# A change to a kernel

A Trainium2 kernel in raw Bass. Each change is traced through the code before it is run; then its result is given, and at the end why.

## The inputs

From the reference program:

~~~python
D_MODEL = 1024
BATCH = 1
SEQ = 256
DEPTH = 1
MEM_LEN = 256
EPS = 1e-6
D_FF = 2816
FFN_RES_WEIGHT = 0.5
CONV_A_WIDTH = D_MODEL
CONV_A_K = 3
SSM_D_INNER = 2 * D_MODEL
SSM_HEAD_DIM = 64
SSM_HEADS = SSM_D_INNER // SSM_HEAD_DIM
SSM_GROUPS = 4
SSM_STATE = 128
SSM_CONV_K = 4
SSM_CHUNK = 128
SSM_CONV_CH = SSM_D_INNER + 2 * SSM_GROUPS * SSM_STATE
XATTN_HEADS = 4
XATTN_HEAD_DIM = D_MODEL // XATTN_HEADS
XATTN_SCALE = 1.0 / math.sqrt(XATTN_HEAD_DIM)
IN_SIZES = (CONV_A_WIDTH, CONV_A_WIDTH, CONV_A_WIDTH,
            SSM_D_INNER, SSM_CONV_CH, SSM_HEADS,
            D_MODEL, D_MODEL)
D_IN_PROJ = sum(IN_SIZES)
IN_SPLITS = tuple(int(v) for v in np.cumsum(IN_SIZES)[:-1])
DEPTH_2 = 2
N_A_LAYERS = DEPTH_2 // 2
N_B_LAYERS = DEPTH_2 - N_A_LAYERS
GDN_HEADS = 6
GDN_DK = 128
GDN_DV = 128
GDN_QK_W = GDN_HEADS * GDN_DK
GDN_V_W = GDN_HEADS * GDN_DV
CONV_K = 4
CHUNK = 64
SWA_HEADS = 12
SWA_KV_HEADS = 2
SWA_DH = 64
SWA_GROUP = SWA_HEADS // SWA_KV_HEADS
def setup_inputs(seed=0):
    out = dict(first_inputs(seed))
    for name, value in second_inputs(seed + 1).items():
        if name != "x":
            out[name + "_2"] = value
    return out
def setup_inputs(seed=0):
    import zlib
    import numpy as np
    out = dict(_drawn_inputs(seed))
    spreads = {}
    factors = {'ffn1_norm': 3.738,
     'ssm_conv_b': 3.065,
     'ssm_d': 6.445,
     'ssm_norm': 4.315,
     'xattn_norm': 8.0,
     'mem_norm': 8.0,
     'ffn2_norm': 6.115,
     'ln_mix_2': 3.074,
     'ln_ffn_2': 2.882,
     'ln_mem_2': 8.0,
     'gdn_norm_2': 5.333,
     'swa_sinks_2': 43.401,
     'ln_kv_2': 8.0}
    for name, (base, spread) in spreads.items():
        noise = np.random.default_rng([zlib.crc32(name.encode()), seed]).standard_normal(out[name].shape)
        drawn = base * np.exp(spread * noise) if base else spread * noise
        out[name] = jnp.asarray(drawn.astype(out[name].dtype))
    for name, factor in factors.items():
        out[name] = (out[name] * factor).astype(out[name].dtype)
    return out
~~~

## The kernel

This version passes the check below. Parts that the changes do not touch are left out, as marked.

~~~python
from contextlib import ExitStack
import numpy as np
import concourse.bass as bass
from concourse import mybir
F32 = mybir.dt.float32
F32R = mybir.dt.float32r
I32 = mybir.dt.int32
ALU = mybir.AluOpType
ACT = mybir.ActivationFunctionType
AX = mybir.AxisListType
P = 128
S = 256
# ... lines 13 to 33 left out
ORDER = [
# ... lines 35 to 39 left out
    ("mem2k", 2, "row"), ("mem2v", 2, "pair"), ("ba", 1, "row"), ("qkv", 9, "row"),
# ... lines 41 to 45 left out
KIND = {name: kind for name, _, kind in ORDER}
# ... lines 47 to 71 left out
HEADS = {"xatt": ["x"] * 4, "matt0": ["m"] * 4, "att2": ["m"] * 4 + ["s"] * 12}
PER = {"xatt": 1, "matt0": 2, "att2": 2}
HEAD0 = {"xatt": 0, "matt0": 4, "att2": 8}
OUT0 = {"xatt": 0, "matt0": 4, "att2": 6}
ATT2 = [("R", 0), ("R", 1), ("T", 0), ("T", 1), ("T", 2), ("R", 2), ("O", 0), ("T", 3), ("T", 4), ("O", 1), ("T", 5), ("T", 6),
        ("R", 3), ("O", 2), ("T", 7), ("T", 8), ("O", 3), ("T", 9), ("T", 10), ("O", 4), ("T", 11), ("T", 12), ("O", 5),
        ("T", 13), ("T", 14), ("O", 6), ("T", 15), ("O", 7)]
# ... lines 79 to 85 stand in the diff
U0 = {}
_u = 0
# ... lines 88 to 93 stand in the diff
_p = 0
for _name, _n in [(g, 8) for g in GAINS] + [
        ("conv_a", 24), ("ssm_conv", 96), ("ssm_conv_b", 24), ("ssm_d", 16), ("ssm_norm", 16),
        ("dt_bias", 1), ("a_log", 1), ("gdn_conv", 72), ("gdn_norm", 1), ("gdn_dt_bias", 1),
        ("gdn_a_log", 1), ("sinks", 12), ("inv_freq", 1), ("eps", 1)]:
    PC[_name] = _p
# ... lines 100 to 108 left out
for _i, _name in enumerate(NORM):
    STAT[_name] = _i + 1
TURN = {n: i for i, n in enumerate([n for n in NORM if n != "final"])}
SPL = {n: i for i, n in enumerate(["ffn0", "mix", "xattn", "ffn1", "mix_a", "ffn2", "kv", "mix_b", "ffn3"])}
# ... lines 113 to 117 left out
XN = {n: i for i, n in enumerate(["mix", "xattn", "mix_a", "kv", "out"])}
def build(nc, x_in, mem_in, mem2_in, pos_in, w_in, par_in, ident_in, ones_in, tri_in, lvl_in, rope_in,
          band_in, out):
    ctx = ExitStack()
    with ctx:
        at = [(nc.sbuf_base + 31) // 32 * 32]
        names = [0]
        def place(name, shape, dt, kb):
            names[0] += 1
            return nc.alloc_sbuf_tensor_at(f"{name}_{names[0]}", shape, dt, offset=at[0] + int(kb * 1024))
# ... lines 128 to 133 left out
        HB = 88
        h_hi = place("h_hi", [P, FT, S], F32R, HB)
        h_lo = place("h_lo", [P, FT, S], F32R, HB + 22)
        WB = HB + 44
        CB = WB + 68
        ident = place("ident", [P, P], F32, CB)
        ones = place("ones", [P, P], F32, CB + 0.5)
        tri = place("tri", [P, 384], F32, CB + 1)
# ... lines 142 to 169 left out
        x_dt = place("x_dt", [P, 4, 2, 512], F32, HB)
        cbm = place("cbm", [P, 4, 384], F32, HB + 16)
        bc = [place("bc", [P, 4, S], F32, WB + 16 + 4 * i) for i in range(2)]
        dec = [place("dec", [P, 4, 384], F32, kb_) for kb_ in (HB + 38, WB + 56, WB + 62)]
# ... lines 174 to 183 left out
        qkv = place("qkv", [P, 18, S], F32, WB)
# ... lines 185 to 188 left out
        lt = place("lt", [P, 6, 384], F32, WB + 38)
        a_t = place("a_t", [P, 6, 384], F32, WB + 47)
        kb = place("kb", [P, 6, S], F32, HB + 12)
        l2sq = [place("l2sq", [P, 2, S], F32, WB + 20 + 2 * i) for i in range(4)]
        grow = [place("grow", [P, S], F32, HB + i) for i in range(7)]
        lrow = place("lrow", [P, S], F32, HB + 8)
        brow = place("brow", [P, S], F32, HB + 9)
        pick = place("pick", [P, 6, P], F32, HB + 18)
        ones_at = place("ones_at", [P, 76], F32, CB + 7.3125)
        ostat = place("ostat", [P, 3, 12], F32, CB + 7.625)
        iX = place("iX", [P, GS, P], F32, HB)
# ... lines 200 to 206 stand in the diff
        r1 = place("r1", [P, 6, P], F32, HB + 12)
        og = place("og", [P, 4, 3, P], F32, HB)
        osq = [place("osq", [P, 3, P], F32, HB + 15 + 1.5 * i) for i in range(2)]
        kz = place("kz", [P, 2, 2, S], F32, HB + 8)
        vz = place("vz", [P, 2, 2, 2, P], F32, HB + 12)
        mkz = place("mkz", [P, 4, S], F32, HB + 16)
        mvz = place("mvz", [P, 2, 4, P], F32, HB + 30)
# ... lines 214 to 223 left out
        bank = [ctx.enter_context(nc.psum_tensor(f"bank{i}", [P, 2, S], F32)) for i in range(8)]
# ... lines 225 to 235 left out
        unit_done, unit_free = sem("unit_done"), sem("unit_free")
        s0_done, acc_part, x_up, x_turned, x_in_done = sem("s0_done"), sem("acc_part"), sem("x_up"), sem("x_turned"), sem("x_in_done")
        n_sq, n_sd, n_rs, n_xn, n_t, n_hi, n_lo = [sem(f"norm_{s}") for s in ("sq", "sd", "rs", "xn", "t", "hi", "lo")]
        m_sq, m_sum, m_sd, m_rs, m_t, mem_hi, mem_lo = [sem(f"mem_{s}") for s in ("sq", "sum", "sd", "rs", "t", "hi", "lo")]
        for s in ("loaded_x0", "loaded_x1", "loaded_par", "loaded_const", "loaded_mem", "loaded_mem2", "loaded_lvl", "loaded_pos", "loaded_band",
                  "ffn_act", "ffn_t", "ffn_hi", "ffn_lo", "short_act", "short_cv", "conv_tap", "conv_first", "conv_act", "short_hi",
# ... lines 242 to 248 stand in the diff
        W = sems
        def bank_of(u):
            return bank[5 + u % 3]
        def done(stage, n=None):
            return P0[stage] + 2 * (NUM[stage] if n is None else n)
        def x_at(name, s):
            change = NORM[name][0]
            k = UPDATES.index(change)
            return 4 * k + (4 if s else 3 if KIND.get(change) == "proj" else 2)
        def stat_of(name, what):
            o = 6 * (STAT[name] % 2) + 2 * ("sum", "root", "rstd").index(what)
# ... lines 260 to 276 left out
        def att2_unit(what, i):
            return U0["att2"] + ATT2.index((what, i))
# ... lines 279 to 281 left out
        ROW_STEPS = ["alog", "abs", "exp", "one", "ln", "den", "rec", "ratio", "log1p", "tiny", "sum", "dt", "la", "ones", "scan"]
        GDN_STEPS = ["zero", "bias"] + ROW_STEPS + ["bexp", "bone", "brec"]
        def chain(eng, s, steps, name, make):
            i = steps.index(name)
# ... lines 286 to 288 left out
        def unit_of(stage, what, i):
            n = att_seq(len(HEADS[stage]), PER[stage]).index((what, i))
# ... lines 291 to 302 left out
        def flat(b):
            return b[:].rearrange("p a c -> p (a c)")
        def quads(b, n=4):
            return b[:].rearrange("p a (k c) -> p (a k) c", k=2)[:, 0:n, :]
# ... lines 307 to 310 left out
        def _(sp):
            for q, (c, h) in enumerate(PIECES):
# ... lines 313 to 321 left out
        @block.gpsimd
        def _(pool):
            def lows(a, n):
                for q in range(a, n):
                    pool.wait_ge(hi_made, q + 1)
# ... lines 327 to 332 stand in the diff
                for c in range(2):
                    nc.gpsimd.tensor_tensor(iE[i % 2][:, 6 * c:6 * c + 6, :], lt[:, :, 256 * c:256 * c + P],
                                            lvl[:, i:i + 1, :].to_broadcast([P, 6, P]), ALU.mult).then_inc(W["lev_p"], 1)
            level(1)
            for li, lev in enumerate(LEVELS[:-1]):
                if li < 4:
                    lows(P0["wo0"] + li, P0["wo0"] + li + 1)
                pool.wait_ge(unit_done, U0[f"inv{lev}"] + 3)
                level(li + 2)
            lows(P0["wo0"] + 4, NPIECE)
        @block.tensor
        def _(pe):
            mm = nc.tensor.matmul
            def row_stage(name, hi, lo, ready=None, tiles=2, sub=None, halves=(0, 1)):
                j0, n = sub or (0, NUM[name])
                for j in range(j0, j0 + n):
# ... lines 349 to 351 left out
                    elif G0[name] + j > 3:
                        pe.wait_ge(row_free, G0[name] + j - 3)
                    for h in halves:
                        q = P0[name] + 2 * j + h
                        pe.wait_ge(split_done, q + 1)
                        for t in range(tiles):
                            for k in range(4):
                                if ready and j == j0 and t == 0:
                                    ready(4 * h + k)
                                a = slice(k * S + t * P, k * S + t * P + P)
# ... lines 362 to 497 left out
            def start_unit(u):
                if u >= 3:
                    pe.wait_ge(unit_free, u - 2)
                return bank_of(u)
# ... lines 502 to 534 left out
            def attention(stage, q_of, k_of, v_of, probs, pt):
                heads, per, h0 = HEADS[stage], PER[stage], HEAD0[stage]
                def scores(i):
                    b = bank[i % 4]
                    if i >= 4:
                        pe.wait_ge(W["at_exp"], h0 + i - 3)
                    kind = heads[i]
# ... lines 542 to 554 left out
                for what, i in att_seq(len(heads), per):
                    b = start_unit(unit_of(stage, what, i))
                    if what == "T":
                        pe.wait_ge(W["at_p"], h0 + i + 1)
# ... lines 559 to 587 left out
            def x_turn(i):
                pe.wait_ge(W["conv_act"], 2 * i + 2)
# ... lines 590 to 635 left out
            pe.wait_ge(W["conv_act"], 12)
# ... lines 637 to 690 left out
            def gain_and_mem2():
                for n in range(2):
                    b = start_unit(U0["gfin"] + n)
                    pe.wait_ge(W["gain_diag"], 1)
                    for k in range(4):
                        m = mm(quads(b)[:, k, :], ones[:], gdiag[:, 4 * n + k, :], start=k == 0, stop=k == 3, skip_group_check=True)
                    m.then_inc(unit_done, 1)
                mem_sum(1, sq_main, bank[NB])
                pe.wait_ge(unit_free, U0["bacols"])
# ... lines 700 to 707 left out
            pe.wait_ge(W["picks"], 2)
            for j in range(9):
                row_stage("qkv", u_hi, u_lo, sub=(j, 1))
                if 2 <= j < 8:
                    n = j - 2
                    pe.wait_ge(W["gl_sq"], n + 1)
                    for t in range(2):
                        r = 2 * n + t + (26 if n >= 3 else 0)
                        m = mm(bank[NB][0:38, 0, :], ones_at[:, 37 - r:75 - r], l2sq[n % 4][:, t, :], start=r == 0, stop=r == 37)
                    m.then_inc(W["gl_sum"], 1)
# ... lines 718 to 724 stand in the diff
            pe.wait_ge(W["g_step"], len(GDN_STEPS))
            for c in range(2):
                m = nc.tensor.transpose(b[:, 0, 64 * c:64 * c + 38], grow[6][0:38, c * P:c * P + P], ident[0:38, 0:38])
            m.then_inc(unit_done, 1)
            pe.wait_ge(W["picks"], 3)
            spread("gc", 0, grow[6])
            spread("gc", 1, grow[6])
            row_stage("mq0", u_hi, u_lo, halves=(0,))
            pe.wait_ge(W["gl_rs"], 2)
            spread("gc", 2, grow[6])
            spread("kb", 0, brow)
            row_stage("mq0", u_hi, u_lo, halves=(1,))
            spread("kb", 1, brow)
            spread("kb", 2, brow)
            spread("kn", 0, lrow)
            def gate(j, h):
                g = G0["gz"] + j
# ... lines 742 to 778 stand in the diff
            pe.wait_ge(row_free, G0["gz"] + 2)
            for li, lev in enumerate(LEVELS):
                last = li == len(LEVELS) - 1
                for n in range(3):
                    b = start_unit(U0[f"inv{lev}"] + n)
                    pe.wait_ge(unit_free, U0[f"inv{lev}"] + n - 2)
                    pe.wait_ge(W["lev_p"], 2 * li + 2)
# ... lines 786 to 795 stand in the diff
                        if not last:
                            mm(b[:, s // 2, o], iY[:, 4 * n + s, :], iQ[:, 4 * n + s, :], start=True, stop=True)
# ... lines 798 to 803 stand in the diff
                    bb = b[:].rearrange("p a (k c) -> p (a k) c", k=2)
                    for h in range(3):
                        m = fn(bb[:, h, :], 3 * n + h)
                    m.then_inc(unit_done, 1)
            memory = attention("matt0", lambda i: [mq[64 * (i % 2):64 * (i % 2) + 64, i // 2, :]],
                               lambda i: [mk[0][64 * (i % 2):64 * (i % 2) + 64, i // 2, :]],
                               lambda i, mc, t: mv[0][:, mc, i * 64:i * 64 + 64], pr_m, pt_s)
            next(memory)
            six("v0", lambda o, h: mm(o, iY[:, h, :], vb[:, 0, h, :], start=True, stop=True))
            gate(2, 0)
            next(memory)
            pe.wait_ge(unit_free, U0["v0"] + 2)
            six("lv", lambda o, h: mm(o, lt[:, h, P:S], vn[0][:, h, :], start=True, stop=True))
            gate(2, 1)
            next(memory)
            pe.wait_ge(unit_free, U0["lv"] + 2)
            six("v1", lambda o, h: mm(o, iY[:, 6 + h, :], r1[:, h, :], start=True, stop=True))
# ... lines 821 to 823 left out
            for n in range(4):
                b = start_unit(U0["o"] + n)
                c, g = n // 2, n % 2
                for t in range(3):
                    h = 3 * g + t
                    m = mm(quads(b)[:, t, :], a_t[:, h, c * P:c * P + P], vn[0][:, h, :], start=True, stop=c == 0)
                    if c:
                        m = mm(quads(b)[:, t, :], a_t[:, h, S:384], vn[1][:, h, :], start=False, stop=True)
# ... lines 832 to 837 left out
            for n in range(4):
# ... lines 839 to 842 left out
                for t in range(3):
                    m = nc.tensor.transpose(quads(b)[:, t, :], og[:, n, t, :], ident[:])
# ... lines 845 to 893 left out
            def heads_out(o):
                b = start_unit(att2_unit("O", o))
                pe.wait_ge(unit_free, att2_unit("T", 2 * o + 1) + 1)
                for t in range(2):
                    h = 2 * o + t
                    for mc in range(2):
                        p0 = P if h >= 4 and mc else 0
# ... lines 901 to 960 left out
        def _(act):
# ... lines 962 to 1020 left out
            def ffn(f, early, before_down=None):
                name, norm = f"ffn{f}_up", f"ffn{f}"
                def gate(j, s):
                    r = 2 * j + s
                    if s:
                        act.wait_ge(piece_done, done(name, 2 * j + 2))
                    else:
                        act.wait_ge(s0_done, S0[name] + j + 1)
                    if j >= 2:
                        act.wait_ge(row_free, G0[name] + 2 * (j - 2) + s + 1)
                    fn(act_g[j % 2][:, s, :], bank[FB[r % 3]][:, 0, :], ACT.Silu,
                       scale=stat_of(norm, "rstd")[:, s:s + 1]).then_inc(W["ffn_act"], 1)
# ... lines 1033 to 1050 left out
            def attention(stage, scale, probs):
                heads, per, h0 = HEADS[stage], PER[stage], HEAD0[stage]
# ... lines 1053 to 1061 left out
                for i, kind in enumerate(heads):
                    act.wait_ge(W["at_max"], h0 + i + 1)
# ... lines 1064 to 1099 left out
            for p in range(2):
                a = P0["gate_a"] + 4 * p
                after(a + 1)
                for s in range(2):
# ... lines 1104 to 1107 left out
                    fn(y_a[:, s, 512 * p:512 * p + 512], flat(bank[(G0["gate_a"] + 2 * p + s) % 4]), ACT.Sigmoid).then_inc(row_free, 1)
# ... lines 1109 to 1124 left out
            def conv(stage, wname, bname, dst, k, n, then=lambda j: None):
# ... lines 1126 to 1136 left out
                def second(j):
                    act.wait_ge(row_free, G0[stage] + j + 1)
                    fn(dst[:, 2 * j:2 * j + 2, :], dst[:, 2 * j:2 * j + 2, :], ACT.Silu).then_inc(W["conv_act"], 1)
# ... lines 1140 to 1158 left out
            def evict(name, p, dst, what):
                for s in range(2):
# ... lines 1161 to 1164 left out
                    fn(dst[:, s, 512 * p:512 * p + 512], flat(bank[(G0[name] + 2 * p + s) % 4]), what).then_inc(row_free, 1)
            def bc_load(hg):
# ... lines 1167 to 1169 left out
                act.dma_start(bc[hg % 2][:].rearrange("p h s -> p (h s)"), src.to_broadcast([P, 4 * S])).then_inc(W[f"bc_landed{hg % 2}"], 16)
# ... lines 1171 to 1175 left out
            def y_square(g):
                for c in range(2):
                    i = 2 * g + c
                    act.wait_ge(W["y_gated"], i + 1)
                    fn(flat(y_bank(g, c)), z[:, c, 512 * g:512 * g + 512], ACT.Square, accum_out=ostat[:, 0, i:i + 1]).then_inc(W["g_sq"], 1)
# ... lines 1181 to 1238 left out
            def merged_hi(s):
                for d in range(2):
                    i = 2 * s + d
                    act.wait_ge(W["mg_t"], i + 1)
                    fn(four(u_hi, d, s), quads(bank[4 + i]), ACT.Copy).then_inc(W["m_hi"], 1)
# ... lines 1244 to 1270 left out
            def mem2_norm():
                mem_squares(1, sq_main)
                for n in range(2):
                    act.wait_ge(unit_done, U0["gfin"] + n + 1)
                    fn(gfin[:, 512 * n:512 * n + 512], flat(bank_of(U0["gfin"] + n)), ACT.Copy, scale=float(P)).then_inc(unit_free, 1)
# ... lines 1276 to 1296 left out
            def l2(j):
# ... lines 1298 to 1305 left out
                if 0 <= n < 6:
                    if n >= 4:
                        act.wait_ge(W["gl_sum"], n - 3)
                    act.wait_ge(W["conv_act"], 12 + n + 1)
                    fn(l2sq[n % 4][:], qkv[:, 2 * n:2 * n + 2, :], ACT.Square).then_inc(W["gl_sq"], 1)
                if j == 7:
                    act.wait_ge(W["gl_sum"], 6)
                    fn(lrow[0:38, :], bank[NB][0:38, 0, :], ACT.Sqrt, bias=col("eps", 0, 0, 38)).then_inc(W["gl_root"], 1)
# ... lines 1314 to 1318 left out
            def gate(j):
                act.wait_ge(piece_done, done("gz", j + 1))
                fn(gz[:, :, S * j:S * j + S], bank[(G0["gz"] + j) % 4 if j < 2 else NB][:], ACT.Silu).then_inc(row_free, 1)
            for n in range(3):
                act.wait_ge(W["gseg"], n + 1)
                fn(gdec[:, 2 * n:2 * n + 2, :], gdec[:, 2 * n:2 * n + 2, :], ACT.Exp).then_inc(W["gexp"], 1)
# ... lines 1325 to 1328 left out
            for li, lev in enumerate(LEVELS):
                for n in range(3):
                    u = U0[f"inv{lev}"] + n
                    act.wait_ge(unit_done, u + 1)
                    if li:
                        act.wait_ge(W["s_step"], 3 * (li - 1) + n + 1)
                    fn(iQ[:, 4 * n:4 * n + 4, :], bank_of(u)[:].rearrange("p a (k c) -> p (a k) c", k=2), ACT.Copy).then_inc(W["lev_q"], 1)
# ... lines 1336 to 1338 left out
            def o_square(n):
# ... lines 1340 to 1342 left out
                fn(osq[n % 2][:], quads(bank_of(U0["o"] + n), 3), ACT.Square).then_inc(W["go_sq"], 1)
# ... lines 1344 to 1355 left out
            for n in range(4):
                u, c, g = U0["on"] + n, n // 2, n % 2
                act.wait_ge(unit_done, u + 1)
                fn(u_hi[:, 3 * g:3 * g + 3, c * P:c * P + P], quads(bank_of(u), 3), ACT.Identity, scale=col("gdn_norm")).then_inc(W["go_hi"], 1)
# ... lines 1360 to 1397 left out
            def out_hi(o):
                u = att2_unit("O", o)
                act.wait_ge(unit_done, u + 1)
                fn(h_hi[:, out_tile("att2", o), :], bank_of(u)[:, 0, :], ACT.Copy).then_inc(W["at_hi"], 1)
# ... lines 1402 to 1440 left out
        def _(dve):
# ... lines 1442 to 1448 left out
            def lo_part(name, s, gain, hi=u_hi, lo=u_lo, turn=None):
                turn = turn or name
                a = slice(s * P, s * P + P)
                for kt in range(KT):
                    if kt % 4 == 0:
                        dve.wait_ge(n_hi, 16 * SPL[name] + 8 * s + kt + 4)
                    v.scalar_tensor_tensor(out=lo[:, kt, a], in0=turned(turn, s, kt), scalar=col(gain, kt), in1=hi[:, kt, a].bitcast(F32),
                                           op0=ALU.mult, op1=ALU.subtract).then_inc(n_lo, 1)
# ... lines 1457 to 1471 left out
            def hid_lo(f, j):
                dve.wait_ge(W["ffn_hi"], 11 * f + j + 1)
                a = slice(2 * j, 2 * j + 2)
                v.tensor_tensor(h_lo[:, a, :], bank[TB][:], h_hi[:, a, :].bitcast(F32), ALU.subtract).then_inc(W["ffn_lo"], 1)
# ... lines 1476 to 1535 left out
                do("la", lambda: v.tensor_scalar(q[1], q[dt], r[5][0:n, 0:1], -1.0, ALU.mult, ALU.mult))
# ... lines 1537 to 1541 left out
            def mem_norm(k, gain, sq, r, hi, lo):
# ... lines 1543 to 1551 left out
                for q in range(4):
                    dve.wait_ge(mem_hi, 4 * k + q + 1)
                    a = slice(2 * q, 2 * q + 2)
                    v.tensor_tensor(lo[:, a, :], sq[:, a, :], hi[:, a, :].bitcast(F32), ALU.subtract).then_inc(mem_lo, 1)
# ... lines 1556 to 1560 left out
            def attention(stage, scale, probs, pt):
                heads, per, h0 = HEADS[stage], PER[stage], HEAD0[stage]
                seq = att_seq(len(heads), per)
                def row_max(i):
                    dve.wait_ge(W["at_score"], h0 + i + 1)
                    v.tensor_reduce(stat(0, i), bank[i % 4][:], AX.X, ALU.max).then_inc(W["at_row"], 1)
                    dve.wait_ge(W["at_row"], h0 + i + 1)
# ... lines 1568 to 1571 left out
                def normalise(i):
                    p = probs[i % 4]
                    dve.wait_ge(W["at_exp"], h0 + i + 1)
# ... lines 1575 to 1580 left out
                def evacuate(n):
# ... lines 1582 to 1587 left out
                    else:
# ... lines 1589 to 1594 left out
                        v.tensor_tensor(lo, o, hi.bitcast(F32), ALU.subtract).then_inc(unit_free, 1)
# ... lines 1596 to 1612 left out
            for kt in range(KT):
                dve.wait_ge(n_hi, 2 * kt + 2)
                v.scalar_tensor_tensor(out=u_lo[:, kt, :], in0=xf[:, kt, :], scalar=col("ffn1_norm", kt), in1=u_hi[:, kt, :].bitcast(F32),
                                       op0=ALU.mult, op1=ALU.subtract).then_inc(n_lo, 2)
            dve.wait_ge(W["loaded_const"], 48)
            for s in range(2):
                for d in range(2):
                    dve.wait_ge(x_turned, 2 * s + d + 1)
                    v.tensor_copy(x[:, s, 512 * d:512 * d + 512], flat(bank[4 + 2 * s + d])).then_inc(x_in_done, 1)
# ... lines 1622 to 1648 left out
            for j in range(4):
# ... lines 1650 to 1653 left out
                v.tensor_tensor(h_lo[:, a, :], cc[:, a, :], h_hi[:, a, :].bitcast(F32), ALU.subtract).then_inc(W["short_lo"], 1)
            for p in range(2):
                for s in range(2):
# ... lines 1657 to 1661 left out
                    v.tensor_tensor(y_a[:, s, a], y_a[:, s, a], flat(bank[(G0["short_out"] + 2 * p + s) % 4]), ALU.mult).then_inc(row_free, 1)
# ... lines 1663 to 1667 left out
            def beside(j):
# ... lines 1669 to 1671 left out
                if j == 6:
                    u = U0["cols"]
                    dve.wait_ge(unit_done, u + 1)
                    v.tensor_copy(cols[:].rearrange("p a h -> p (a h)"), bank_of(u)[:, 0, 0:P]).then_inc(unit_free, 1)
                    dve.wait_ge(unit_free, u + 1)
                if 7 <= j < 11:
                    i = j - 7
                    for c in range(2):
                        u = U0["xn"] + 2 * i + c
                        dve.wait_ge(unit_done, u + 1)
                        v.tensor_tensor(x_dt[:, i, c, :].rearrange("p (h c) -> p h c", c=64),
                                        flat(bank_of(u)).rearrange("p (h c) -> p h c", c=64),
                                        cols[:, c, 8 * i:8 * i + 8].unsqueeze(2).to_broadcast([P, 8, 64]), ALU.mult).then_inc(unit_free, 1)
            cnt = taps("xbc", "ssm_conv", xbc, 4, 12, 0, beside)
            for g in range(4):
                u = U0["cb"] + g
                dve.wait_ge(unit_done, u + 1)
                v.tensor_tensor(cbm[:, g, :], flat(bank_of(u))[:, 0:384], tri[:], ALU.mult).then_inc(unit_free, 1)
# ... lines 1690 to 1698 left out
            def y_gate(g):
                dve.wait_ge(W["y_mm"], 2 * g + 2)
                a = slice(512 * g, 512 * g + 512)
                for c in range(2):
                    v.tensor_tensor(z[:, c, a], z[:, c, a], flat(y_bank(g, c)), ALU.mult).then_inc(W["y_gated"], 1)
# ... lines 1704 to 1720 left out
            for hg in range(NHG):
# ... lines 1722 to 1727 left out
                v.tensor_tensor(dec[hg % 3][:], dec[hg % 3][:], cbm[:, hg // 2:hg // 2 + 1, :].to_broadcast([P, 4, 384]), ALU.mult).then_inc(W["decay"], 1)
# ... lines 1729 to 1749 left out
            def merged_lo(i):
                s, d = i // 2, i % 2
                dve.wait_ge(W["m_hi"], i + 1)
                v.tensor_tensor(four(u_lo, d, s), quads(bank[4 + i]), four(u_hi, d, s).bitcast(F32), ALU.subtract).then_inc(W["m_lo"], 1)
# ... lines 1754 to 1768 left out
            def values(p):
                for s in range(2):
                    if s:
                        dve.wait_ge(piece_done, P0["mem_v"] + 4 * p + 4)
                    else:
                        dve.wait_ge(s0_done, S0["mem_v"] + p + 1)
                    v.tensor_copy(v_n[:, s, 512 * p:512 * p + 512], flat(bank[(G0["mem_v"] + 2 * p + s) % 4])).then_inc(row_free, 1)
# ... lines 1776 to 1798 left out
            dve.wait_ge(unit_free, U0["bacols"])
            dve.wait_ge(x_up, 4 * UPDATES.index("final"))
# ... lines 1801 to 1825 left out
            v.memset(ones_at[:], 0.0).then_inc(W["picks"], 1)
            dve.wait_ge(W["picks"], 1)
            v.memset(ones_at[:, 37:38], 1.0).then_inc(W["picks"], 1)
            for p0 in (0, 32):
                m = v.tensor_copy(pick[p0:p0 + 6, :, :], ident[p0:p0 + 6, p0:p0 + 6].unsqueeze(2).to_broadcast([6, 6, P]))
            m.then_inc(W["picks"], 1)
            gates = row_chain(W["g_step"], GDN_STEPS, grow, 6, 3, 6)
            SHARE = [1, 1, 3, 3, 4]
            def beside(j):
# ... lines 1835 to 1837 left out
                if j == 5:
                    chain(dve, W["g_step"], GDN_STEPS, "bone", lambda: v.tensor_scalar(grow[5][32:38, :], grow[6][32:38, :], 1.0, None, ALU.add))
                    chain(dve, W["g_step"], GDN_STEPS, "brec", lambda: v.reciprocal(grow[6][32:38, :], grow[5][32:38, :]))
                if j == 7:
                    dve.wait_ge(W["gl_root"], 1)
                    v.reciprocal(lrow[0:38, :], lrow[0:38, :]).then_inc(W["gl_rs"], 1)
                    dve.wait_ge(W["gl_rs"], 1)
                    v.tensor_tensor(brow[32:38, :], lrow[32:38, :], grow[6][32:38, :], ALU.mult).then_inc(W["gl_rs"], 1)
            taps("qkv", "gdn_conv", qkv, 4, 9, cnt, beside)
            u = U0["bacols"]
            dve.wait_ge(unit_done, u + 1)
            cf = cols[:].rearrange("p a h -> p (a h)")
            v.tensor_copy(cf[:, 0:P].rearrange("p (k c) -> p k c", c=64)[:, :, 0:38],
                          bank_of(u)[:, 0, 0:P].rearrange("p (k c) -> p k c", c=64)[:, :, 0:38]).then_inc(unit_free, 1)
            dve.wait_ge(unit_free, U0["bacols"] + 1)
            for n in range(3):
                u = U0["gc"] + n
                b = bank_of(u)
                dve.wait_ge(unit_done, u + 1)
                for t in range(2):
                    hh = 2 * n + t
                    v.tensor_scalar(gdec[:, hh, 0:S], b[:, t, :], cf[:, hh:hh + 1], 0.0, ALU.subtract, ALU.min)
                    m = v.tensor_scalar(gdec[:, hh, S:384], b[:, t, P:S], cf[:, 64 + hh:65 + hh], 0.0, ALU.subtract, ALU.min)
                m.then_inc(W["gseg"], 1)
                dve.wait_ge(W["gseg"], n + 1)
                dve.sem_inc(unit_free, 1)
# ... lines 1864 to 1905 stand in the diff
                v.tensor_copy(iX[:, 4 * n:4 * n + 4, :], quads(bank_of(u))).then_inc(unit_free, 1)
# ... lines 1907 to 1912 stand in the diff
                    if not last:
                        v.tensor_tensor(iX[:, a, :], iX[:, a, :], quads(bank_of(u0 + n)), ALU.subtract).then_inc(unit_free, 1)
                        v.tensor_tensor(iY[:, a, :], iY[:, a, :], quads(bank[n]), ALU.subtract).then_inc(W["lev_x"], 1)
                    else:
                        v.tensor_tensor(iY[:, a, :], iY[:, a, :], quads(bank[n]), ALU.subtract).then_inc(unit_free, 1)
# ... lines 1918 to 1920 left out
            for n in range(2):
                u = U0["v0"] + n
                dve.wait_ge(unit_done, u + 1)
                v.tensor_copy(vn[0][:, 3 * n:3 * n + 3, :], quads(bank_of(u), 3)).then_inc(unit_free, 1)
            next(memory)
            for n in range(2):
                u = U0["lv"] + n
                dve.wait_ge(unit_done, u + 1)
                v.tensor_tensor(r1[:, 3 * n:3 * n + 3, :], vb[:, 1, 3 * n:3 * n + 3, :], quads(bank_of(u), 3), ALU.subtract).then_inc(unit_free, 1)
            next(memory)
            for n in range(2):
                u = U0["v1"] + n
                dve.wait_ge(unit_done, u + 1)
                v.tensor_copy(vn[1][:, 3 * n:3 * n + 3, :], quads(bank_of(u), 3)).then_inc(unit_free, 1)
            next(memory)
            next(memory)
            def o_sum(n):
                dve.wait_ge(W["go_sq"], n + 1)
                v.tensor_reduce(ostat[:, 0, 3 * n:3 * n + 3], osq[n % 2][:], AX.X, ALU.add).then_inc(W["go_sum"], 1)
            def o_gated(n):
# ... lines 1941 to 1947 left out
                for t in range(3):
                    h = 3 * g + t
                    m = v.scalar_tensor_tensor(out=og[:, n, t, :], in0=quads(bank_of(u))[:, t, :], scalar=r[:, t:t + 1],
# ... lines 1951 to 1961 left out
            for n in range(4):
# ... lines 1963 to 1965 left out
                v.scalar_tensor_tensor(out=u_lo[:, 3 * g:3 * g + 3, a], in0=quads(bank_of(u), 3), scalar=col("gdn_norm"),
                                       in1=u_hi[:, 3 * g:3 * g + 3, a].bitcast(F32), op0=ALU.mult, op1=ALU.subtract).then_inc(unit_free, 1)
# ... lines 1968 to 2017 left out
            def rope(n):
# ... lines 2019 to 2022 left out
                v.tensor_tensor(rtmp[0][:], b[:], cs[:, 0:1, :].to_broadcast([P, 2, S]), ALU.mult).then_inc(W["rope_cs"], 1)
                v.tensor_tensor(rtmp[1][:], b[:], cs[:, 1:2, :].to_broadcast([P, 2, S]), ALU.mult).then_inc(W["rope_cs"], 1)
# ... lines 2025 to 2045 left out
            def turned_out(n):
                u = att2_unit("R", n)
                dve.wait_ge(unit_done, u + 1)
                if n == 0:
                    v.tensor_copy(kz[0:64, 0, :, :], bank_of(u)[0:64])
                    v.tensor_copy(kz[64:P, 1, :, :], bank_of(u)[64:P]).then_inc(unit_free, 1)
                else:
                    v.tensor_copy(q2[:, 2 * n - 2:2 * n, :], bank_of(u)[:]).then_inc(unit_free, 1)
            def probs_out(i):
# ... lines 2055 to 2057 left out
                v.tensor_copy(flat(pt_s[i % 4])[:, 0:n], flat(bank_of(u))[:, 0:n]).then_inc(unit_free, 1)
            def out_lo(o):
                u, t = att2_unit("O", o), out_tile("att2", o)
                dve.wait_ge(W["at_hi"], OUT0["att2"] + o + 1)
                v.tensor_tensor(h_lo[:, t, :], bank_of(u)[:, 0, :], h_hi[:, t, :].bitcast(F32), ALU.subtract).then_inc(unit_free, 1)
# ... lines 2063 to 2065 left out
            v.tensor_copy(ident_r[:], ident[:]).then_inc(W["band_up"], 1)
# ... lines 2067 to 2110 left out
def _constants():
    i = np.arange(P)
    tri = np.zeros((P, 384), np.float32)
    keep = (i[None, :] >= i[:, None]).astype(np.float32)
    tri[:, 0:P], tri[:, P:2 * P], tri[:, 2 * P:] = keep, 1.0, keep
    lvl = np.zeros((P, 7, P), np.float32)
# ... lines 2117 to 2132 left out
    return np.eye(P, dtype=np.float32), np.full((P, P), 1.0 / P, np.float32), tri, lvl, rot, inv, band
# ... lines 2134 to 2147 left out
def kernel(**inputs):
# ... lines 2149 to 2151 left out
    ident, ones, tri, lvl, rot, inv, band = _constants()
# ... lines 2153 to 2206 left out
~~~

## The check

Each version is built for the chip and then run in the instruction-level simulator with its race detector on. The run must end, and the outputs must be finite and agree with the reference within bounds. A version can fail by a data race, a semaphore race, a deadlock, NaN or inf, wrong values, a read of memory that it has not written, or a refusal by the build. The simulator fills memory that was never written with NaN and refuses most reads of bytes that still belong to an earlier tile. The race detector takes semaphore waits and drains, with what follows from them, as order. Queue order serves between TensorE's matmuls and transposes, except in the row-tile case below; on another engine it does not order a compute instruction's write after an earlier compute instruction's read, whatever the distance. It also counts as data races, when nothing orders them, two engines on one PSUM bank and 32-partition quadrant, reads included; two matmuls from different row tiles of one tiling mode into one bank and quadrant; and two Pool instructions in which different Q7 cores both read or both write the same 16 partitions, the cores being counted from each operand's start partition. A wait on an engine's compute instruction covers its earlier compute instructions. Most reads of SBUF or PSUM bytes last written under another tensor's name are refused, padding included.

## Change 1, to the kernel above

~~~diff
--- before.py
+++ after.py
@@ -79,7 +79,7 @@
 GS = 12
 LEVELS = [2, 4, 8, 16, 32, 64]
 SMALL = [("cols", 1), ("xn", 8), ("cb", 4), ("xatt", 8), ("gfin", 2),
-         ("bacols", 1), ("gc", 3), ("kb", 3), ("kn", 3), ("qn", 3), ("vb", 4), ("la", 12), ("x0", 3)]
+         ("bacols", 1), ("gc", 3), ("kb", 3), ("kn", 3), ("la", 6), ("x0", 3)]
 SMALL += [(f"inv{b}", 3) for b in LEVELS]
 SMALL += [("v0", 2), ("matt0_a", 1), ("lv", 2), ("matt0_b", 1), ("v1", 2), ("matt0_c", 2), ("o", 4), ("matt0_d", 2), ("on", 4),
           ("att2", 28)]
@@ -88,6 +88,10 @@
 for _name, _n in SMALL:
     U0[_name] = _u
     _u += _n
+EXTRA = [("qn", 0), ("qn", 1), ("qn", 2), ("vb", 0), ("vb", 1), ("vb", 2), ("vb", 3), ("at", 0), ("at", 1), ("at", 2), ("at", 3),
+         ("at", 4), ("at", 5)]
+EXTRA_AT = {lev: EXTRA[3 + 2 * i:5 + 2 * i] for i, lev in enumerate(LEVELS)}
+EXTRA_BANK = [3, 4, 2] + [4 - i % 2 for i in range(10)]
 GAINS = ["ffn1_norm", "mix_norm", "mem_norm", "xattn_norm", "ffn2_norm", "ln_mem_2", "final_norm",
          "ln_mix_a", "ln_ffn_a", "ln_kv_2", "ln_mix_b", "ln_ffn_b", "ln_final_2"]
 PC = {}
@@ -200,7 +204,7 @@
         iY = place("iY", [P, GS, P], F32, HB + 6)
         iQ = place("iQ", [P, GS, P], F32, HB + 12)
         iE = [place("iE", [P, GS, P], F32, HB + 18 + 6 * i) for i in range(2)]
-        gdec = place("gdec", [P, 6, 384], F32, HB + 24)
+        gdec = place("gdec", [P, 6, 384], F32, WB + 56)
         lvl = place("lvl", [P, 7, P], F32, HB + 33)
         vb = place("vb", [P, 2, 6, P], F32, HB + 37)
         vn = [place("vn", [P, 6, P], F32, HB + 18 + 3 * i) for i in range(2)]
@@ -242,7 +246,7 @@
                   "short_lo", "row_step", "scratch", "bc_landed0", "bc_landed1", "seg", "seg_exp", "decay", "x_d", "y_mm", "y_gated",
                   "g_sq", "g_sd", "g_rs", "g_n", "y_t", "y_hi", "y_lo", "mg_part", "merged", "mg_t", "m_hi", "m_lo", "at_score",
                   "at_max", "at_row", "at_exp", "at_den", "at_p", "at_hi", "sink_up", "band_up", "at_rec", "rope_cs", "zeroed", "mem_heads", "s_step", "gl_sq", "gl_sum",
-                  "gl_root", "gl_rs", "picks", "g_step", "gseg", "gexp", "gdecay", "lev_e", "lev_p", "lev_q", "lev_x", "go_sq",
+                  "gl_root", "gl_rs", "picks", "g_step", "gseg", "ex_done", "ex_free", "gexp", "gdecay", "lev_e", "lev_p", "lev_q", "lev_x", "go_sq",
                   "go_sum", "go_root", "go_rs", "go_hi", "rope_tab", "rope_sin", "rope_t", "gain_diag", "out_made",
                   "out_done"):
             sem(s)
@@ -327,6 +331,10 @@
                     nc.gpsimd.tensor_tensor(w_lo[:, q % RAW, :], raw[:, q % RAW, :],
                                             w_hi[:, q % HI, :].bitcast(F32), ALU.subtract).then_inc(split_done, 1)
             lows(0, P0["wo0"])
+            for n in range(3):
+                pool.wait_ge(W["gexp"], n + 1)
+                nc.gpsimd.tensor_tensor(gdec[:, 2 * n:2 * n + 2, :], gdec[:, 2 * n:2 * n + 2, :],
+                                        tri[:].unsqueeze(1).to_broadcast([P, 2, 384]), ALU.mult).then_inc(W["gdecay"], 1)
             pool.wait_ge(W["loaded_lvl"], 16)
             pool.wait_ge(unit_free, U0["x0"])
             def level(i):
@@ -718,7 +726,7 @@
             def spread(stage, n, rows_):
                 b = start_unit(U0[stage] + n)
                 for t in range(2):
-                    p0 = 0 if stage in ("gc", "qn") else 32
+                    p0 = 0 if stage == "gc" else 32
                     m = mm(b[:, t, :], pick[p0:p0 + 6, 2 * n + t, :], rows_[p0:p0 + 6, :], start=True, stop=True)
                 m.then_inc(unit_done, 1)
             b = start_unit(U0["bacols"])
@@ -742,37 +750,42 @@
                 if h == 0:
                     pe.wait_ge(row_free, g - 3)
                 nat_piece("gz", j, h, bank[g % 4 if j < 2 else NB], u_hi, u_lo)
+            def extra(kind, n):
+                e = EXTRA.index((kind, n))
+                b = bank[EXTRA_BANK[e]]
+                if e >= 3:
+                    pe.wait_ge(W["ex_free"], e - 1)
+                if kind == "qn":
+                    for t in range(2):
+                        m = mm(b[:, t, :], pick[0:6, 2 * n + t, :], lrow[0:6, :], start=True, stop=True)
+                elif kind == "vb":
+                    c, h0 = n // 2, 3 * (n % 2)
+                    for h in range(3):
+                        m = nc.tensor.transpose(quads(b)[:, h, :], qkv[:, 12 + h0 + h, c * P:c * P + P], ident[:])
+                else:
+                    pe.wait_ge(W["ex_free"], 3)
+                    mm(b[:, 0, :], qkv[:, 6 + n, 0:P], qkv[:, n, :], start=True, stop=True)
+                    m = mm(b[:, 1, 0:P], qkv[:, 6 + n, P:S], qkv[:, n, P:S], start=True, stop=True)
+                m.then_inc(W["ex_done"], 1)
             gate(0, 0)
             spread("kn", 1, lrow)
             spread("kn", 2, lrow)
-            spread("qn", 0, lrow)
+            for h in range(6):
+                if h == 2:
+                    for n in range(3):
+                        extra("qn", n)
+                b = start_unit(U0["la"] + h)
+                if h == 0:
+                    pe.wait_ge(unit_free, U0["la"])
+                mm(b[:, 0, :], qkv[:, 6 + h, 0:P], kb[:, h, :], start=True, stop=True)
+                mm(b[:, 1, 0:P], qkv[:, 6 + h, P:S], kb[:, h, P:S], start=True, stop=True).then_inc(unit_done, 1)
             gate(0, 1)
-            spread("qn", 1, lrow)
-            spread("qn", 2, lrow)
-            def values(n):
-                c, h0 = n // 2, 3 * (n % 2)
-                b = start_unit(U0["vb"] + n)
-                for h in range(3):
-                    m = nc.tensor.transpose(quads(b)[:, h, :], qkv[:, 12 + h0 + h, c * P:c * P + P], ident[:])
-                m.then_inc(unit_done, 1)
-            pe.wait_ge(W["conv_act"], 21)
-            values(0)
             gate(1, 0)
-            values(1)
-            values(2)
-            values(3)
-            gate(1, 1)
-            for n in range(12):
-                h = n // 2
-                b = start_unit(U0["la"] + n)
-                if n == 0:
-                    pe.wait_ge(unit_free, U0["vb"])
-                r = kb[:, h] if n % 2 == 0 else qkv[:, h]
-                mm(b[:, 0, :], qkv[:, 6 + h, 0:P], r, start=True, stop=True)
-                mm(b[:, 1, 0:P], qkv[:, 6 + h, P:S], r[:, P:S], start=True, stop=True).then_inc(unit_done, 1)
             for n in range(3):
+                if n == 1:
+                    gate(1, 1)
                 b = start_unit(U0["x0"] + n)
-                pe.wait_ge(W["lev_x"], 1)
+                pe.wait_ge(W["lev_x"], 2 if n else 1)
                 for s in range(4):
                     m = nc.tensor.transpose(b[:, s // 2, s % 2 * P:s % 2 * P + P], iY[:, 4 * n + s, :], ident[:])
                 m.then_inc(unit_done, 1)
@@ -786,10 +799,16 @@
                     for s in range(4):
                         m = mm(b[:, s // 2, s % 2 * P:s % 2 * P + P], iE[(li + 1) % 2][:, 4 * n + s, :], iX[:, 4 * n + s, :], start=True, stop=True)
                     m.then_inc(unit_done, 1)
+                for kind, n in EXTRA_AT[lev]:
+                    if kind == "vb":
+                        pe.wait_ge(W["conv_act"], 21)
+                    extra(kind, n)
+                if li == 0:
+                    pe.wait_ge(W["ex_free"], 3)
                 for n in range(3):
                     pe.wait_ge(W["lev_q"], 3 * li + n + 1)
                     if li:
-                        pe.wait_ge(W["lev_x"], 1 + 3 * (li - 1) + n + 1)
+                        pe.wait_ge(W["lev_x"], 2 + 3 * (li - 1) + n + 1)
                     b, b2 = bank_of(U0[f"inv{lev}"] + n), bank[n]
                     for s in range(4):
                         o = slice(s % 2 * P, s % 2 * P + P)
@@ -798,6 +817,7 @@
                         m = mm(b2[:, s // 2, o], iQ[:, 4 * n + s, :], iY[:, 4 * n + s, :], start=True, stop=True)
                     m.then_inc(W["s_step"], 1)
             pe.wait_ge(unit_free, U0["v0"])
+            pe.wait_ge(W["ex_free"], len(EXTRA))
             def six(stage, fn):
                 for n in range(2):
                     b = start_unit(U0[stage] + n)
@@ -1864,42 +1884,45 @@
             def scaled(stage, n):
                 u = U0[stage] + n
                 dve.wait_ge(unit_done, u + 1)
-                a = slice(2 * n, 2 * n + 2) if stage == "qn" else slice(6 + 2 * n, 8 + 2 * n)
+                a = slice(6 + 2 * n, 8 + 2 * n)
                 if stage == "kb":
                     v.tensor_tensor(kb[:, 2 * n:2 * n + 2, :], qkv[:, a, :], bank_of(u)[:], ALU.mult).then_inc(unit_free, 1)
                 else:
-                    v.scalar_tensor_tensor(out=qkv[:, a, :], in0=bank_of(u)[:], scalar=float(P) ** -0.5 if stage == "qn" else 1.0,
-                                           in1=qkv[:, a, :], op0=ALU.mult, op1=ALU.mult).then_inc(unit_free, 1)
+                    v.tensor_tensor(qkv[:, a, :], bank_of(u)[:], qkv[:, a, :], ALU.mult).then_inc(unit_free, 1)
             scaled("kb", 0)
             scaled("kb", 1)
             scaled("kb", 2)
             copy_rows("mq0", lambda j: mq[:])
             for n in range(3):
                 scaled("kn", n)
-            for n in range(3):
-                scaled("qn", n)
-            for n in range(4):
-                u, c, h0 = U0["vb"] + n, n // 2, 3 * (n % 2)
+            dve.wait_ge(W["gdecay"], 3)
+            for h in range(6):
+                u = U0["la"] + h
                 dve.wait_ge(unit_done, u + 1)
-                v.tensor_tensor(vb[:, c, h0:h0 + 3, :], quads(bank_of(u), 3),
-                                cf[:, 64 * c + 32 + h0:64 * c + 35 + h0].unsqueeze(2).to_broadcast([P, 3, P]), ALU.mult).then_inc(unit_free, 1)
-            for n in range(3):
-                dve.wait_ge(W["gexp"], n + 1)
-                v.tensor_tensor(gdec[:, 2 * n:2 * n + 2, :], gdec[:, 2 * n:2 * n + 2, :],
-                                tri[:].unsqueeze(1).to_broadcast([P, 2, 384]), ALU.mult).then_inc(W["gdecay"], 1)
-            dve.wait_ge(W["gdecay"], 3)
-            for n in range(12):
-                u, h = U0["la"] + n, n // 2
-                dve.wait_ge(unit_done, u + 1)
-                v.tensor_tensor((lt if n % 2 == 0 else a_t)[:, h, :], flat(bank_of(u))[:, 0:384], gdec[:, h, :], ALU.mult).then_inc(unit_free, 1)
+                v.tensor_tensor(lt[:, h, :], flat(bank_of(u))[:, 0:384], gdec[:, h, :], ALU.mult).then_inc(unit_free, 1)
+            def extra(kind, n):
+                e = EXTRA.index((kind, n))
+                b = bank[EXTRA_BANK[e]]
+                dve.wait_ge(W["ex_done"], e + 1)
+                if kind == "qn":
+                    a = slice(2 * n, 2 * n + 2)
+                    i = v.scalar_tensor_tensor(out=qkv[:, a, :], in0=b[:], scalar=float(P) ** -0.5, in1=qkv[:, a, :], op0=ALU.mult, op1=ALU.mult)
+                elif kind == "vb":
+                    c, h0 = n // 2, 3 * (n % 2)
+                    i = v.tensor_tensor(vb[:, c, h0:h0 + 3, :], quads(b, 3),
+                                        cf[:, 64 * c + 32 + h0:64 * c + 35 + h0].unsqueeze(2).to_broadcast([P, 3, P]), ALU.mult)
+                else:
+                    i = v.tensor_tensor(a_t[:, n, :], flat(b)[:, 0:384], gdec[:, n, :], ALU.mult)
+                i.then_inc(W["ex_free"], 1)
             dve.wait_ge(unit_free, U0["x0"])
             dve.wait_ge(W["loaded_lvl"], 16)
+            dve.wait_ge(W["ex_done"], 3)
             for c in range(2):
-                v.tensor_tensor(iE[0][:, 6 * c:6 * c + 6, :], lt[:, :, 256 * c:256 * c + P],
-                                lvl[:, 0:1, :].to_broadcast([P, 6, P]), ALU.mult).then_inc(W["lev_e"], 1)
-            dve.wait_ge(W["lev_e"], 2)
-            v.tensor_tensor(iY[:], ident[:].unsqueeze(1).to_broadcast([P, GS, P]), iE[0][:], ALU.subtract).then_inc(W["lev_x"], 1)
-            dve.wait_ge(W["lev_x"], 1)
+                a = slice(6 * c, 6 * c + 6)
+                v.tensor_tensor(iE[0][:, a, :], lt[:, :, 256 * c:256 * c + P], lvl[:, 0:1, :].to_broadcast([P, 6, P]), ALU.mult).then_inc(W["lev_e"], 1)
+                dve.wait_ge(W["lev_e"], c + 1)
+                v.tensor_tensor(iY[:, a, :], ident[:].unsqueeze(1).to_broadcast([P, 6, P]), iE[0][:, a, :], ALU.subtract).then_inc(W["lev_x"], 1)
+            dve.wait_ge(W["lev_x"], 2)
             for n in range(3):
                 u = U0["x0"] + n
                 dve.wait_ge(unit_done, u + 1)
@@ -1907,6 +1930,11 @@
             for li, lev in enumerate(LEVELS):
                 last = li == len(LEVELS) - 1
                 u0 = U0[f"inv{lev}"]
+                if li == 0:
+                    for n in range(3):
+                        extra("qn", n)
+                for kind, n in EXTRA_AT[lev]:
+                    extra(kind, n)
                 for n in range(3):
                     a = slice(4 * n, 4 * n + 4)
                     dve.wait_ge(W["s_step"], 3 * li + n + 1)
~~~

### Trace

1. Hunks in order.
- `SMALL` drops `qn` and `vb` and cuts `la` from 12 to 6, so later units shift by 13.
- `EXTRA`, `EXTRA_AT` and `EXTRA_BANK` are new: 13 jobs on banks 3,4,2, then 4,3,4,3 and so on.
- `gdec` moves from HB+24 to WB+56.
- Semaphores `ex_done` and `ex_free` are added.
- Pool takes over the `tri` product on `gdec` (`gdecay`).
- On PE, `spread` loses qn, `extra` appears, and gates and `la` are reordered. `lev_x` waits become 1/2 and then `2 + ...`, and the final wait is `ex_free` 13.
- On DVE, `la` evacuates only `lt`; `extra` evacuates qn, vb and at; `iE[0]` and `iY` are made in two halves.

2. Unit counts. Every freed unit needs one `unit_free`. The six `la` units each get one from the `lt` product. The qn, vb and at jobs increment only `ex_free`. `bank_of(u)` follows the shifted index on both sides. PE at `la+0` waits `unit_free >= U0["la"]`, so kn 2 is done. At h=2 it needs `la+0`, already met; at h=3 it needs `la+1`, which is DVE's first `la` product. The counts agree.

3. Extra banks. PE waits `ex_free >= e - 1` for e>=3. For e=3 (bank 4) that is 2, so qn0 and qn1 are freed, and qn1 held bank 4. For e=4 (bank 3), 3 is more than qn0 needs. For e=5 (bank 4), 4 covers e=3. For e=12 (`EXTRA_BANK[12]`=3), 11 covers e=10, which held bank 3. DVE waits `ex_done >= e+1` in the same order. `EXTRA_AT[2]`=EXTRA[3:5] and `EXTRA_AT[64]`=EXTRA[13-2:13], so all ten are covered.

4. Are banks 3,4,2 free when qn starts? The `unit_free >= U0["la"]` wait covers DVE's kn 2 and so `copy_rows("mq0", ...)` and the qkv taps before it. NB was read by ACT's Sqrt before `gl_root`; PE waited `gl_rs` 2, which follows it. Gate (0,0) is an open accumulation in `bank[g % 4]`, and gate (0,1) comes after qn. If G0["gz"]%4 were 2 or 3, qn would destroy it. The `ORDER` lines that fix G0 are left out. The printed lines show no conflict, and this stays a residue.

5. Bank 2 against level products `bank[n]`: `if li == 0: pe.wait_ge(W["ex_free"], 3)` stands before the loop that writes b2, so qn2 is evacuated first. Banks 0 and 1 still sit behind `row_free >= G0["gz"]+2`. After the levels, attention scores in banks 0 to 3 and gate 2 in NB sit behind `ex_free` 13.

6. Buffers that qn reads late. `pick` is HB+18..21, under `iE[0]` (HB+18..24). `lrow` is HB+8..9, under `iY` (HB+6..12). DVE has `dve.wait_ge(W["ex_done"], 3)` before the `iE[0]` write, so both reads are over. Pool's level(1) writes `iE[1]` at HB+24..30, where `gdec` no longer lives. The move is needed because at reads `gdec` up to the last level. `kb` (HB+12..18) lies under `iQ`, which ACT writes only after inv2 `unit_done`, later on PE than all `la` reads.

7. `gdec` now occupies WB+56..65 (6*384*4 = 9216 bytes). `a_t` ends at WB+56 and CB is at WB+68. The printed neighbours are `dec` slots from the earlier SSM phase. Other tensors there are left out. Both gseg writes fill 0:S and S:384, so all columns are written under the name `gdec` before Exp.

8. Pool's new product has two SBUF inputs and an SBUF output, which is legal. `gexp` follows `gseg`, which follows DVE's `loaded_const` 48 wait, so `tri` is ordered. Each Q7 core works its own 16 partitions, so the cross-core warning in the Trainium skill's GPSIMD Engine Reference does not apply. DVE waits `gdecay` 3 before reading, and the at reads come later under the same wait.

9. Does the Pool order close a cycle? Pool does `lows(0, P0["wo0"])` first, so every gz piece must be split before `gdecay`. PE reaches `la` h=3 with only gate (0,0) consumed, leaving five gz pieces unconsumed. The printed Pool loop already holds more: at li=3 it splits wo0+3 while gz 2 (two pieces) and wo0..wo0+3 are unconsumed, six in all, and level(5) depends on it. So the rings hold at least six, and five fit. There remains where `hi_made` for the last gz piece is raised. If an unseen instruction put it after ACT's gate(0), which waits for PE's (0,1), the loop would close. Those lines are left out. With six slots, that piece needs only the last mq0 piece consumed, which precedes gate(0,0).

10. Level 0 ordering. PE's inv2 units need `unit_free` up to all x0, which DVE does before its extras. DVE then runs qn0..2 (`ex_done` 3, long met), so PE's vb0 gets `ex_free` 2. DVE's vb0 and vb1 wait `ex_done` 4 and 5, which PE raises before its `lev_q` waits; `conv_act` 21 depends only on the conv. DVE then waits `s_step` 1, which PE reaches after `ex_free` 3. No cycle. In a middle level (lev 16, li=3) at0.. wait only for earlier `ex_free`. In the last level at4 and at5 end at 13.

11. `lev_x`. Two initial increments come from c=0 and c=1. x0 n=0 reads `iY` slots 0..3 with wait 1 (slots 0..5 done); n=1 reads 4..7 with wait 2. At li=1, n=0 PE waits 3, the first level product. At li=5, n=2 it waits 2+12+3=17, and the total is 2+5*3=17. DVE waits `lev_e` c+1 before reading `iE[0]`, as the Trainium skill's VectorE page requires for same-engine reads, and `lev_x` 2 before going on.

12. Data of the extras. at reads `qkv[:, n]` after `ex_free` 3, hence after scaling, and k tiles after kn. vb transposes q, k, v tile 12+h0+h after `conv_act` 21; more exactly these are v tiles only. `r1` reads `vb[:, 1]` after lv `unit_done`, behind PE's `ex_free` 13. `a_t` is read in o, behind the same wait. The qn scale `float(P) ** -0.5` is kept, and kn's factor was 1.0. `cf` and `qkv` are read during the levels now; no printed write but the qn scaling of `qkv` lands on them there.

13. Row tiles: qn uses partitions 0:6 in banks 3,4,2, kn uses 32:38 in banks 5 to 7, so no bank is shared.

14. Weighing: every printed dependency closes. The riskiest new access is DVE's `iE[0]`/`iY` write over `pick` and `lrow`, closed by `dve.wait_ge(W["ex_done"], 3)`. The residues are the gz bank residue, the WB+56 neighbours and the place of `hi_made`, the last of which would give a deadlock. The forecast is a pass.

Verdict before the run: it passes the check (chance of passing: 73 in 100).

### Result

The version passed the check. It also gave the right result on a Trainium2 chip.

## Why change 1 passed

A near version read memory that it had not written, or went out of bounds:

~~~text
RuntimeError: Attempt to read data for sbuf tensor pick_113_161 (id: 118) accessed memory that's potentially conflicting with
  - iE_119_167 (line 130, 
~~~

From that version to this one (the hunks that bear on the fault; 4 others are left out):

~~~diff
--- before.py
+++ after.py
@@ -91,5 +91,6 @@
 EXTRA = [("qn", 0), ("qn", 1), ("qn", 2), ("vb", 0), ("vb", 1), ("vb", 2), ("vb", 3), ("at", 0), ("at", 1), ("at", 2), ("at", 3),
          ("at", 4), ("at", 5)]
-EXTRA_AT = {lev: EXTRA[2 * i:2 * i + 2 if i < 5 else None] for i, lev in enumerate(LEVELS)}
+EXTRA_AT = {lev: EXTRA[3 + 2 * i:5 + 2 * i] for i, lev in enumerate(LEVELS)}
+EXTRA_BANK = [3, 4, 2] + [4 - i % 2 for i in range(10)]
 GAINS = ["ffn1_norm", "mix_norm", "mem_norm", "xattn_norm", "ffn2_norm", "ln_mem_2", "final_norm",
          "ln_mix_a", "ln_ffn_a", "ln_kv_2", "ln_mix_b", "ln_ffn_b", "ln_final_2"]
@@ -779,4 +768,18 @@
                     m = mm(b[:, 1, 0:P], qkv[:, 6 + n, P:S], qkv[:, n, P:S], start=True, stop=True)
                 m.then_inc(W["ex_done"], 1)
+            gate(0, 0)
+            spread("kn", 1, lrow)
+            spread("kn", 2, lrow)
+            for h in range(6):
+                if h == 2:
+                    for n in range(3):
+                        extra("qn", n)
+                b = start_unit(U0["la"] + h)
+                if h == 0:
+                    pe.wait_ge(unit_free, U0["la"])
+                mm(b[:, 0, :], qkv[:, 6 + h, 0:P], kb[:, h, :], start=True, stop=True)
+                mm(b[:, 1, 0:P], qkv[:, 6 + h, P:S], kb[:, h, P:S], start=True, stop=True).then_inc(unit_done, 1)
+            gate(0, 1)
+            gate(1, 0)
             for n in range(3):
                 if n == 1:
@@ -1912,4 +1917,5 @@
             dve.wait_ge(unit_free, U0["x0"])
             dve.wait_ge(W["loaded_lvl"], 16)
+            dve.wait_ge(W["ex_done"], 3)
             for c in range(2):
                 a = slice(6 * c, 6 * c + 6)
@@ -1925,4 +1931,7 @@
                 last = li == len(LEVELS) - 1
                 u0 = U0[f"inv{lev}"]
+                if li == 0:
+                    for n in range(3):
+                        extra("qn", n)
                 for kind, n in EXTRA_AT[lev]:
                     extra(kind, n)
~~~

The easiest place to break is `pick`. It is placed at HB + 18 and takes 3 KiB, and `iE[0]` is placed at the same offset. `lrow` at HB + 8 likewise lies inside `iY`, HB + 6 to HB + 12. The qn matmuls read `pick[0:6, ...]` and `lrow[0:6, :]`, so they must finish before DVE builds `iE[0]` and `iY`.

Here PE issues all three `extra("qn", n)` in the `la` loop at `h == 2`. DVE holds at `dve.wait_ge(W["ex_done"], 3)` before its first write of `iE[0]`. Each `ex_done` increment sits on the last matmul of its job, and a wait on it covers the earlier ones. DVE then scales the products from PSUM at `li == 0`, so it no longer needs `pick`.

The near version sliced `EXTRA[2 * i:...]`. That put qn 0 and 1 into level 2 and qn 2 into level 4, after DVE had written `iE[0]`. The message names both buffers: a read of `pick_113_161` met bytes of `iE_119_167`. Counting the printed `place` calls on from `pick` gives 119 to `iE[0]`. The rule, that most reads of bytes last written under another tensor's name are refused, comes from the check and the message.

The trace in hindsight. The forecast was right. Step 6 decided it: `pick` under `iE[0]`, closed by `ex_done` 3.

Step 3 is false in "`EXTRA_AT[64]`=EXTRA[13-2:13]": for i = 5 the slice is `EXTRA[13:15]`, which is empty; at 4 and at 5 belong to level 32. Step 10 repeats this in "In the last level at4 and at5 end at 13", and its "(lev 16, li=3) at0.." should be at 2 and at 3. Step 6's "up to the last level" should be level 32.

Step 4's "If G0["gz"]%4 were 2 or 3" is incomplete: remainder 1 would put gate 1 in bank 2, over qn 2.

Steps 4, 7 and 9 rested on left-out lines. The pass settles, for this build, the gz bank, the neighbours at WB + 56 and the place of `hi_made`.

To carry over. When work is moved later past the reuse of its scratch space, compute which tensors overlap its operands and find the wait that holds the overlaying write until the last read is done.
